# A change to a kernel

A Trainium2 kernel in raw Bass. Each change is traced through the code before it is run; then its result is given, and at the end why.

## The inputs

From the reference program:

~~~python
D_MODEL = 1024
BATCH = 1
SEQ = 1024
DEPTH = 1
HEAD_DIM = 64
NSA_HEADS = 8
NSA_KV_GROUPS = 2
NSA_HPG = NSA_HEADS // NSA_KV_GROUPS
NSA_WIDTH = NSA_HEADS * HEAD_DIM
CMP_BLOCK = 32
CMP_STRIDE = 16
SLC_BLOCK = 64
SLC_TOPK = 16
WIN = 512
FORCE_SCORE = 1.0e4
DIL_HEADS = 8
DIL_WIDTH = DIL_HEADS * HEAD_DIM
DIL_PATTERNS = ((128, 1), (512, 4), (2048, 16))
Q_BLOCK = 128
RMS_EPS = 1e-6
N_ALIBI_HEADS = NSA_HEADS + DIL_HEADS
C_NSA_Q = NSA_WIDTH
C_NSA_KV = 6 * NSA_KV_GROUPS * HEAD_DIM
C_NSA_GATE = 3 * NSA_HEADS
C_NSA_Z = NSA_WIDTH
C_DIL_QKV = 3 * DIL_WIDTH
C_DIL_Z = DIL_WIDTH
C_MERGE = 2 * D_MODEL
C_IN = C_NSA_Q + C_NSA_KV + C_NSA_GATE + C_NSA_Z + C_DIL_QKV + C_DIL_Z + C_MERGE
kernel_name = 'nsa_dilated_hybrid_block'
_drawn_inputs = setup_inputs
def setup_inputs(seed: int = 0) -> dict:
    key = jax.random.key(seed)
    ks = jax.random.split(key, 13)
    hd = HEAD_DIM
    def nrm(k, shape, scale):
        return jax.random.normal(k, shape, jnp.float32) * scale
    return {
        'x': nrm(ks[0], (BATCH, SEQ, D_MODEL), 1.0),
        'norm_g': 1.0 + nrm(ks[1], (DEPTH, D_MODEL), 0.05),
        'w_in': nrm(ks[2], (DEPTH, D_MODEL, C_IN), D_MODEL ** -0.5),
        'cmp_pos_k': nrm(ks[3], (DEPTH, CMP_BLOCK, hd), 0.1),
        'cmp_w1_k': nrm(ks[4], (DEPTH, CMP_BLOCK, hd, hd), (CMP_BLOCK * hd) ** -0.5),
        'cmp_w2_k': nrm(ks[5], (DEPTH, hd, hd), hd ** -0.5),
        'cmp_pos_v': nrm(ks[6], (DEPTH, CMP_BLOCK, hd), 0.1),
        'cmp_w1_v': nrm(ks[7], (DEPTH, CMP_BLOCK, hd, hd), (CMP_BLOCK * hd) ** -0.5),
        'cmp_w2_v': nrm(ks[8], (DEPTH, hd, hd), hd ** -0.5),
        'w_br_nsa': nrm(ks[9], (DEPTH, NSA_WIDTH, D_MODEL), NSA_WIDTH ** -0.5),
        'w_br_dil': nrm(ks[10], (DEPTH, DIL_WIDTH, D_MODEL), DIL_WIDTH ** -0.5),
        'w_out': nrm(ks[11], (DEPTH, D_MODEL, D_MODEL), D_MODEL ** -0.5),
        'final_g': 1.0 + nrm(ks[12], (D_MODEL,), 0.05),
    }
def setup_inputs(seed=0):
    import zlib
    import numpy as np
    out = dict(_drawn_inputs(seed))
    spreads = {}
    factors = {'norm_g': 3.587, 'cmp_pos_k': 8.0, 'cmp_w1_k': 3.6, 'cmp_w2_k': 3.553, 'cmp_pos_v': 5.347}
    for name, (base, spread) in spreads.items():
        noise = np.random.default_rng([zlib.crc32(name.encode()), seed]).standard_normal(out[name].shape)
        drawn = base * np.exp(spread * noise) if base else spread * noise
        out[name] = __import__('jax').numpy.asarray(drawn.astype(out[name].dtype))
    for name, factor in factors.items():
        out[name] = (out[name] * factor).astype(out[name].dtype)
    return out
~~~

## The kernel

This version passes the check below. Parts that the changes do not touch are left out, as marked.

~~~python
import concourse.bass as bass
from concourse import mybir
from contextlib import ExitStack
P = 128
D = 1024
T = 1024
NT = T // P
KT = D // P
DH = 64
NH = 8
NG = 2
HPG = NH // NG
CMP_BLOCK, CMP_STRIDE = 32, 16
NCMP = (T - CMP_BLOCK) // CMP_STRIDE + 1
CP = 64
WIN_TILES = 512 // P
AUG = 20
MROW = 96
KBR = 3
# ... lines 20 to 26 left out
C_GATE, C_ZN, C_DQ, C_DK, C_DV, C_ZD, C_MG = 1280, 1304, 1816, 2328, 2840, 3352, 3864
NGATE = 3 * NH
U_KSLC, U_KWIN, U_Q, U_DQ, U_DK = 0, 1, 2, 6, 10
NUNIT = 14
def program(nc, x, norm_g, w_in, pos_k, w1_k, w2_k, pos_v, w1_v, w2_v, w_br_nsa, w_br_dil, w_out, final_g,
            ident_in, masks_in, kaug_in, kaug_cmp_in, qaug_in, dil_log_in, out):
    f32, r32, b16 = mybir.dt.float32, mybir.dt.float32r, mybir.dt.bfloat16
# ... lines 34 to 41 left out
    qk_hi = nc.dram_tensor("qk_hi", (NUNIT, P, T), f32, kind="Internal").ap()
    qk_lo = nc.dram_tensor("qk_lo", (NUNIT, P, T), f32, kind="Internal").ap()
    v_dil = nc.dram_tensor("v_dil", (T, NH, 2, DH), f32, kind="Internal").ap()
    kaug = nc.dram_tensor("kaug", (2, MROW + 2 * KBR - DH, T), f32, kind="Internal").ap()
    qaug = nc.dram_tensor("qaug", (2 * NH, MROW - DH, T), f32, kind="Internal").ap()
    dil_log = nc.dram_tensor("dil_log", (2, 2, P, T), f32, kind="Internal").ap()
    top = ExitStack()
    with top:
        def sbuf(ctx, name, shape, dt=f32):
            return ctx.enter_context(nc.sbuf_tensor(name, shape, dt))
        def sem(ctx, name):
            return ctx.enter_context(nc.semaphore(name))
# ... lines 54 to 58 left out
        o_nsa = sbuf(top, "o_nsa", [P, NH // 2, T])
        xh = sbuf(top, "xh", [P, KT, T], r32)
        xl = sbuf(top, "xl", [P, KT, T], r32)
# ... lines 62 to 66 left out
        def log_parts(dve, dst, src, tmp, least, done, base):
# ... lines 68 to 73 left out
            log_step(dve, done, base + 3, nc.vector.tensor_scalar, dst, a.bitcast(bits), -127.0, LN2, ALU.add, ALU.mult)
            log_step(dve, done, base + 4, nc.vector.tensor_scalar, b, b, -1.5, None, ALU.add)
            log_step(dve, done, base + 5, nc.vector.tensor_scalar, c, b, LOG_POLY[LOG_DEGREE], None, ALU.mult)
        def log_polynomial(dve, dst, tmp, done, base):
            _, b, c = tmp
# ... lines 79 to 84 stand in the diff
        m_cmp, m_cmp_t = masks[:, 4 * P:4 * P + NT * CP], masks[0:CP, 4 * P + NT * CP:]
        v_nsa = sbuf(scope_v, "v_nsa", [P, NT, 2, NG, VS], r32)
        lgate = sbuf(scope_v, "lgate", [P, NT, KBR, NH])
        kc = sbuf(scope_v, "kc", [P, NG, 2, CP], r32)
        vc = sbuf(scope_v, "vc", [CP, NG, VS], r32)
# ... lines 90 to 97 stand in the diff
        evl = [sbuf(scope, f"evl{i}", [P, T], r32) for i in range(2)]
        src = sbuf(scope, "src", [P, 2, T])
        srcb = sbuf(scope, "srcb", [P, CMP_BLOCK, CP])
        w1bd = o_nsa[:, :, :].rearrange("p n (a e) -> p (n a) e", e=P)
        w2bd = sbuf(scope, "w2bd", [P, 2, P])
        posT = sbuf(scope, "posT", [P, 2, CMP_BLOCK])
        hid = sbuf(scope, "hid", [P, 2, CP])
        cth = sbuf(scope, "cth", [P, CP], r32)
        ctl = sbuf(scope, "ctl", [P, CP], r32)
# ... lines 107 to 112 left out
        junk = w1bd[:, 8:16, :].rearrange("p a b -> p (a b)")
        stat = sbuf(scope, "stat", [P, 4, NT])
        TU = [(C_KCMP, "src0"), (C_VCMP, "src1"), (C_KSLC, U_KSLC), (C_KWIN, U_KWIN)]
        TU += [(C_Q + P * i, U_Q + i) for i in range(4)]
        TD = [(C_DQ + P * i, U_DQ + i) for i in range(4)] + [(C_DK + P * i, U_DK + i) for i in range(4)]
# ... lines 118 to 124 stand in the diff
        for step in PLAN:
            piece0.append(a)
            use0.append(b)
            tun.append(c)
            spill.append(d)
# ... lines 130 to 135 left out
        s_const = sem(scope, "s_const")
        s_copy = sem(scope, "s_copy")
        s_aug = sem(scope, "s_aug")
        s_x = [sem(scope, f"s_x{i}") for i in range(2)]
        s_raw = [sem(scope, f"s_raw{i}") for i in range(NRAW)]
        s_w1 = sem(scope, "s_w1")
        s_cst = sem(scope, "s_cst")
        s_sq, s_ms, s_rt, s_ri, s_xs, s_xn = (sem(scope, n) for n in ("s_sq", "s_ms", "s_rt", "s_ri", "s_xs", "s_xn"))
        s_zero = sem(scope, "s_zero")
        s_blk = sem(scope, "s_blk")
        s_whi, s_wlo = sem(scope, "s_whi"), sem(scope, "s_wlo")
        s_mm = sem(scope, "s_mm")
        s_hi, s_lo = sem(scope, "s_hi"), sem(scope, "s_lo")
        s_sp = [sem(scope, f"s_sp{i}") for i in range(2)]
        s_kc = sem(scope, "s_kc")
        s_gel, s_tanh, s_hid = sem(scope, "s_gel"), sem(scope, "s_tanh"), sem(scope, "s_hid")
        s_pos = sem(scope, "s_pos")
        s_gate, s_log = sem(scope, "s_gate"), sem(scope, "s_log")
        block = nc.Block()
        with block:
# ... lines 156 to 165 left out
            def _(sp):
# ... lines 167 to 177 left out
                for i, step in enumerate(PLAN):
                    for view, q in pieces(i):
                        if p >= NRAW:
                            sp.wait_ge(s_wlo, p - NRAW + 1)
                        if step[0] == "t":
                            sp.dma_start(raw[p % NRAW][:, :].rearrange("p (k c) -> p k c", k=KT), view).then_inc(s_raw[p % NRAW], 16)
                        elif step[1] == 1:
                            sp.dma_start(raw[p % NRAW][:, :].rearrange("p (k c) -> p k c", k=2),
                                         w_in_v[:, 2 * q:2 * q + 2, C_DV:C_DV + 512]).then_inc(s_raw[p % NRAW], 16)
                        else:
                            dst = raw[p % NRAW][:, 0:2 * nwidth(0)].rearrange("p (k c) -> p k c", k=2)
# ... lines 189 to 194 stand in the diff
                    for q in range(NPIECE[step[0]]):
                        if (piece0[i] + q) % NRAW == p % NRAW:
                            count += 32 if step == ("n", 0) else 16
                        if piece0[i] + q == p:
                            return count
            def halves(i, buf_t, buf_n, q):
                step = PLAN[i]
# ... lines 202 to 207 left out
            def _(pool):
                pool.dma_start(masks[:, :], masks_in).then_inc(s_aug, 16)
                pool.dma_start(identr[:, :], ident_in).then_inc(s_aug, 16)
                for g in range(NG):
                    pool.dma_start(kc[DH:MROW + 2 * KBR, g, 1, :], kaug_cmp_in).then_inc(s_aug, 16)
# ... lines 213 to 223 left out
                for copy, given in ((kaug, kaug_in), (qaug, qaug_in), (dil_log, dil_log_in)):
                    pool.dma_start(copy, given).then_inc(s_copy, 16)
                ns = 0
                for i, step in enumerate(PLAN):
                    if step[0] == "t" and not isinstance(step[2], str):
                        pool.wait_ge(s_lo, use0[i] + 1)
                        pool.dma_start(qk_hi[step[2]], words(evh[ns % 2][:, :])).then_inc(s_sp[ns % 2], 16)
                        pool.dma_start(qk_lo[step[2]], words(evl[ns % 2][:, :])).then_inc(s_sp[ns % 2], 16)
                        ns += 1
                    if step == ("n", 1):
                        for n in range(NT):
                            pool.wait_ge(s_lo, use0[i] + n + 1)
                            pool.dma_start(v_dil[n * P:(n + 1) * P, :, 0, :],
                                           words(evh[ns % 2][:, 0:512]).rearrange("p (h d) -> p h d", d=DH)).then_inc(s_sp[ns % 2], 16)
                            pool.dma_start(v_dil[n * P:(n + 1) * P, :, 1, :],
                                           words(evl[ns % 2][:, 0:512]).rearrange("p (h d) -> p h d", d=DH)).then_inc(s_sp[ns % 2], 16)
                            ns += 1
                    if step == ("c", 0):
                        pool.wait_ge(s_mm, use0[i] + 1)
# ... lines 243 to 245 left out
                    if step == ("c", 1):
                        pool.wait_ge(s_lo, use0[i] + 1)
# ... lines 248 to 251 left out
                pool.wait_ge(s_sp[0], 16 * ns)
                pool.wait_ge(s_sp[1], 16 * ns)
                pool.wait_ge(s_kc, 96)
                pool.wait_ge(s_aug, 64)
                pool.wait_ge(s_copy, 48)
            @block.scalar
            def _(act):
                act.wait_ge(s_const, 16 * 2)
                nc.scalar.activation(identb[:, :], ident[:, :], ACT.Copy).then_inc(s_cst, 1)
# ... lines 261 to 267 left out
                for n in range(NT + 1):
                    if n < NT:
                        sumsq(n)
                    if n:
                        act.wait_ge(s_mm, n)
                        nc.scalar.activation(xh[:, :, (n - 1) * P:n * P], ps[:, (n - 1) % 4, :].rearrange("p (k t) -> p k t", k=KT),
                                             ACT.Copy).then_inc(s_hi, 1)
                def split(i):
                    step = PLAN[i]
                    for q in range(NPIECE[step[0]]):
                        p = piece0[i] + q
                        act.wait_ge(s_raw[p % NRAW], raw_count(p))
                        if step[0] == "t" and tun[i] >= 2:
                            before = max(j for j in range(i) if PLAN[j][0] == "t" and tun[j] == tun[i] - 2)
                            act.wait_ge(s_mm, use0[before] + 1)
                        if step == ("n", 1):
                            act.wait_ge(s_mm, use0[PLAN.index(("n", 0))] + NT)
                        s, h = halves(i, wth, wnh, q)
                        nc.scalar.activation(h, s, ACT.Copy).then_inc(s_whi, 1)
# ... lines 287 to 332 left out
            def _(dve):
# ... lines 334 to 348 left out
                def split(i):
                    for q in range(NPIECE[PLAN[i][0]]):
                        p = piece0[i] + q
                        dve.wait_ge(s_whi, p + 1)
                        s, h = halves(i, wth, wnh, q)
                        _, l = halves(i, wtl, wnl, q)
                        nc.vector.tensor_tensor(l, s, h.bitcast(f32), ALU.subtract).then_inc(s_wlo, 1)
                def evict(i):
# ... lines 357 to 380 left out
                    else:
# ... lines 382 to 396 left out
                        elif c == 1:
                            nc.vector.tensor_tensor(ctl[:, :], ps[:, u % 4, 0:CP], cth[:, :].bitcast(f32), ALU.subtract).then_inc(s_lo, 1)
                        else:
                            nc.vector.tensor_tensor(vc[:, :, DH:VS], ps[0:DH, u % 4, 0:P].rearrange("p (g d) -> p g d", g=NG),
                                                    vc[:, :, 0:DH].bitcast(f32), ALU.subtract).then_inc(s_lo, 1)
                def blocks(c):
                    if c == 1:
                        dve.wait_ge(s_mm, use0[PLAN.index(("c", 0))] + 1)
                    if c == 0:
                        dve.wait_ge(s_pos, 64)
                        dve.wait_ge(s_hi, use0[1] + 1)
                    a = src[:, c, :].rearrange("p (n s) -> p s n", s=CMP_STRIDE)
                    for r in range(2):
                        nc.vector.tensor_tensor(srcb[:, r * CMP_STRIDE:(r + 1) * CMP_STRIDE, 0:NCMP], a[:, :, r:r + NCMP],
                                                posT[:, c, r * CMP_STRIDE:(r + 1) * CMP_STRIDE].unsqueeze(2).to_broadcast([P, CMP_STRIDE, NCMP]),
                                                ALU.add).then_inc(s_blk, 1)
# ... lines 413 to 428 left out
            def _(pe):
# ... lines 430 to 433 left out
                for n in range(NT):
# ... lines 435 to 438 left out
                    last.then_inc(s_mm, 1)
                pe.wait_ge(s_lo, NT)
                for i, step in enumerate(PLAN):
                    if step[0] == "t":
# ... lines 443 to 445 left out
                        for half in range(2):
                            cols = slice(half * 512, half * 512 + 512)
# ... lines 448 to 451 left out
                        last.then_inc(s_mm, 1)
                    elif step[0] == "n":
                        pe.wait_ge(s_wlo, piece0[i] + 4)
                        w = nwidth(step[1])
                        for n in range(NT):
                            u = use0[i] + n
                            slot_free(u)
                            rows = slice(n * P, n * P + P)
# ... lines 460 to 463 left out
                            last.then_inc(s_mm, 1)
                    else:
# ... lines 466 to 478 left out
                        last.then_inc(s_mm, 1)
        scope.close()
        def attention(kind, o_t):
            nsa = kind == "nsa"
# ... lines 483 to 486 left out
            NQB = 2
            LAG = 4
            AFTER_M = 3
            LEAD, TAIL = (3, 5) if nsa else (2, 3)
            nbr = 3 if nsa else 1
# ... lines 492 to 502 stand in the diff
            res = sbuf(scope, f"{kind}_res", [P, T])
            negm = sbuf(scope, f"{kind}_negm", [P, 2, NT, nbr])
            sums = sbuf(scope, f"{kind}_sums", [P, 2, NT, nbr])
            lsum = sbuf(scope, f"{kind}_lsum", [P, NT * nbr])
            lg_tmp = [sbuf(scope, f"{kind}_lg{i}", [P, NT * nbr]) for i in range(3)]
            negl = sbuf(scope, f"{kind}_negl", [P, NT, nbr])
            negl2 = sbuf(scope, f"{kind}_negl2", [P, NT, 2 * nbr], r32)
            if not nsa:
                vd = [sbuf(scope, f"dil_v{i}", [P, NT, VS], r32) for i in range(2)]
                dlog_h = [sbuf(scope, f"dil_logh{i}", [P, NT * P], r32) for i in range(2)]
                dlog_l = [sbuf(scope, f"dil_logl{i}", [P, NEAR * P], r32) for i in range(2)]
            s_load = [sem(scope, f"{kind}_load{i}") for i in range(NQB)]
            s_vload = [sem(scope, f"{kind}_vload{i}") for i in range(2)]
            s_k = [sem(scope, f"{kind}_k{i}") for i in range(2)]
            s_dlog = [sem(scope, f"{kind}_dlog{i}") for i in range(2)]
            s_kaug = [sem(scope, f"{kind}_kaug{i}") for i in range(2)]
            s_s, s_ra, s_hi, s_lod, s_lop, s_pv, s_max, s_log, s_spl, s_ev, s_add, s_m = (
                sem(scope, f"{kind}_{n}") for n in ("s", "ra", "hi", "lod", "lop", "pv", "max", "log", "spl", "ev", "add", "m"))
            first, second = {}, {}
# ... lines 522 to 563 left out
            at = {e: i for i, e in enumerate(items)}
# ... lines 565 to 603 left out
            def scores_at(i, rows, c0, c1):
                b, first_col = bank[i]
                return psf[rows, b * 512 + c0 - first_col:b * 512 + c1 - first_col]
# ... lines 607 to 609 left out
            with block:
                @block.sync
                def _(sp):
                    def keys(i, u, rows, done, aug):
                        sp.dma_start(ka[i][0:DH, :].bitcast(f32), qk_hi[u, rows, :]).then_inc(done, 16)
                        sp.dma_start(ka[i][DH:P, :].bitcast(f32), qk_hi[u, rows, :]).then_inc(done, 16)
                        sp.dma_start(kb[i][0:DH, :].bitcast(f32), qk_lo[u, rows, :]).then_inc(done, 16)
# ... lines 617 to 622 stand in the diff
                        if h >= NQB:
# ... lines 624 to 639 stand in the diff
                                    sp.dma_start(dlog_h[i][:, :].bitcast(f32), dil_log[0, i]).then_inc(s_dlog[i], 16)
                                    sp.dma_start(dlog_l[i][:, :].bitcast(f32), dil_log[1, i, :, first_near:first_near + NEAR * P]).then_inc(s_dlog[i], 16)
                            if h >= 2:
                                sp.wait_ge(s_pv, p2_at[second[h - 2][-1]] + 1)
                            sp.dma_start(vd[b][:, :, :].bitcast(f32),
                                         v_dil[:, h, :, :].rearrange("(n p) a c -> p n (a c)", p=P)).then_inc(s_vload[b], 16)
                @block.gpsimd
                def _(pool):
                    def add(h):
                        rows = slice(h % 2 * DH, h % 2 * DH + DH)
                        pool.wait_ge(s_ev, 4 * h + 4)
                        if h:
                            pool.wait_ge(s_add, h)
                        if lows:
                            pool.wait_ge(s_lop, lows)
                        nc.gpsimd.tensor_tensor(o_t[rows, h // 2, :], o_t[rows, h // 2, :], res[rows, :], ALU.add).then_inc(s_add, 1)
                    lows = adds = 0
                    for i, e in enumerate(items):
                        for h, when in taken_before.items():
                            if when == i:
                                add(h)
                                adds += 1
                        if e[0] == "p2" and on_pool[p2_at[e]]:
# ... lines 663 to 671 left out
                            nc.gpsimd.tensor_tensor(pl[c % NHL][0:n, lo:hi], prob[c % NPR][0:n, lo:hi],
                                                    ph[c % NHL][0:n, lo:hi].bitcast(f32), ALU.subtract).then_inc(s_lop, 1)
                    add(NH - 1)
                @block.tensor
                def _(pe):
                    def scores(i, e):
                        if frees[i]:
                            pe.wait_ge(s_ra, frees[i])
                        if e[0] == "p1":
# ... lines 681 to 694 stand in the diff
                            kk = 2 * g + br if nsa else b
                            for c0, c1 in banks(0, k1 - k0):
                                keys = slice(k0 + c0, k0 + c1)
                                nc.tensor.matmul(scores_at(i, slice(0, P), c0, c1), q[0], ka[kk][:, keys], start=True, stop=False)
                                if nsa:
                                    marks = [(n * P - k0, n * P - k0 + P, identb[:, :], m_diag)]
                                    if br and n >= WIN_TILES:
# ... lines 702 to 710 left out
                                last = nc.tensor.matmul(scores_at(i, slice(0, P), c0, c1), q[1], kb[kk][0:DH + AUG, keys], start=False, stop=not marks)
                                for y, (x0, x1, one, mk) in enumerate(marks):
                                    last = nc.tensor.matmul(scores_at(i, slice(0, P), x0, x1), one, mk, start=False, stop=y == len(marks) - 1)
                            if nsa and br:
                                dst = scores_at(i, slice(0, P), k1 - k0, k1 - k0 + CP)
# ... lines 716 to 722 left out
                        else:
                            _, h, m, br = e
                            b, bq, g = h % 2, h % NQB, h // HPG
# ... lines 726 to 753 left out
                        last.then_inc(s_s, 1)
                    def values(e):
                        _, h, m, br = e
# ... lines 757 to 780 left out
                def _(act):
                    nmax = 0
                    def take(h):
                        act.wait_ge(s_pv, p2_at[second[h][-1]] + 1)
                        if h >= 2:
                            act.wait_ge(s_add, h - 1)
                        rows = slice(h % 2 * DH, h % 2 * DH + DH)
# ... lines 788 to 790 left out
                    for i in act_order:
# ... lines 792 to 795 left out
                        if e[0] == "p1":
                            _, h, n, br = e
                            k1 = (n + 1 - (max(0, n - WIN_TILES) if br else 0)) * P
# ... lines 799 to 804 left out
                        elif e[0] == "m":
                            act.wait_ge(s_s, i + 1)
                            nc.scalar.activation(qb[e[1] % NQB][MROW:krows, :], scores_at(i, slice(0, 2 * nbr), 0, T), ACT.Copy).then_inc(s_ra, 1)
                            act.wait_ge(s_ra, reads[i])
                            act.sem_inc(s_m, 1)
                        else:
                            _, h, m, br = e
# ... lines 812 to 814 left out
                            act.wait_ge(s_s, i + 1)
# ... lines 816 to 818 left out
                            nc.scalar.activation(prob[c % NPR][0:n, lo:hi], scores_at(i, slice(0, n), lo, hi), ACT.Exp).then_inc(s_ra, 1)
                    take(NH - 1)
                @block.vector
                def _(dve):
                    def parts(c):
                        _, h, m, br = p2s[c]
                        lo, hi = span(br, m)
                        n = CP if br == 2 else P
                        dve.wait_ge(s_ra, reads[at[p2s[c]]])
# ... lines 828 to 830 left out
                        if not on_pool[c]:
                            dve.wait_ge(s_hi, c + 1)
                            nc.vector.tensor_tensor(pl[c % NHL][0:n, lo:hi], prob[c % NPR][0:n, lo:hi],
                                                    ph[c % NHL][0:n, lo:hi].bitcast(f32), ALU.subtract).then_inc(s_lod, 1)
                    def finish(h, stage, nmax):
                        base = LOG * h + nsa
                        tmp = [t[:, :] for t in lg_tmp]
                        if stage == 0:
                            dve.wait_ge(s_ra, reads[at[first[h][-1]]])
# ... lines 840 to 845 left out
                        else:
                            n2 = negl2[:, :, :].rearrange("p n (b t) -> p n b t", t=2)
                            dve.wait_ge(s_log, base + sum(LOG_STEPS))
                            nc.vector.tensor_tensor(negl[:, :, :], negm[:, h % 2, :, :], lsum[:, :].rearrange("p (n b) -> p n b", b=nbr),
                                                    ALU.subtract).then_inc(s_spl, 1)
                            dve.wait_ge(s_spl, SPL * h + 1)
                            if nsa:
                                nc.vector.tensor_tensor(negl[:, :, :], negl[:, :, :], lgate[:, :, :, h], ALU.add).then_inc(s_spl, 1)
# ... lines 854 to 858 left out
                            nc.vector.tensor_tensor(n2[:, :, :, 1], negl[:, :, :], n2[:, :, :, 0].bitcast(f32), ALU.subtract).then_inc(s_spl, 1)
                    nmax, ready, summed, finishing = 0, [], None, None
                    for e in events:
                        if e[0] == "p1":
                            _, h, n, br = e
                            i = at[e]
                            k1 = (n + 1 - (max(0, n - WIN_TILES) if br else 0)) * P
                            nm = negm[:, h % 2, n, :]
                            dve.wait_ge(s_s, i + 1)
                            if e == first[h][0] and h >= 2:
                                dve.wait_ge(s_spl, SPL * (h - 1))
                            if br and n == 0:
                                nc.vector.tensor_reduce(nm[:, 2:3], scores_at(i, slice(0, P), k1, k1 + CP), AX.X, ALU.max, negate=True).then_inc(s_log, 1)
                                dve.wait_ge(s_log, LOG * h + 1)
                                nc.vector.tensor_scalar(nm[:, 2:3], nm[:, 2:3], -FLOOR, None, ALU.min).then_inc(s_max, 1)
                            elif br:
                                nc.vector.tensor_reduce(nm[:, 2:3], scores_at(i, slice(0, P), k1, k1 + CP), AX.X, ALU.max, negate=True).then_inc(s_max, 1)
                            nc.vector.tensor_reduce(nm[:, br:br + 1], scores_at(i, slice(0, P), 0, k1), AX.X, ALU.max, negate=True).then_inc(s_max, 1)
# ... lines 877 to 886 left out
                        if e[0] == "p1" and e == first[e[1]][-1]:
                            summed, finishing = e[1], (-1 if nsa else 0)
# ... lines 889 to 891 left out
        attention("nsa", o_nsa)
        scope_v.close()
        o_d = sbuf(top, "o_d", [P, NH // 2, T])
        raw_z = sbuf(top, "raw_z", [P, KT * P])
        s_raw_z = sem(top, "s_raw_z")
        attention("dil", o_d)
        scope = ExitStack()
        gh = sbuf(scope, "gh", [P, 2 * NH // 2, T], r32)
# ... lines 900 to 922 stand in the diff
        NZ = NH
        NM = 3 * KT
        NPC = NZ + NM + KT
        z_cols = [C_ZN + P * i for i in range(4)] + [C_ZD + P * i for i in range(4)]
        br_v = [w[0].rearrange("(k p) c -> p k c", p=P) for w in (w_br_nsa, w_br_dil)]
        wo_v = w_out[0].rearrange("(k p) e -> p k e", p=P)
        def m_step(i):
            return divmod(i - NZ, 3)
        def loads(i):
            return 2 if NZ <= i < NZ + NM and m_step(i)[1] == 2 else 1
        def raw_count(i):
            return 16 * sum(loads(j) for j in range(i % 3, i + 1, 3))
        def used(i):
            if i < NZ:
                return i + 1
            m, part = m_step(i)
            return NZ + 4 * m + (1, 2, 4)[part]
        block = nc.Block()
        with block:
            @block.sync
            def _(sp):
                for i in range(1, NPC):
                    dst = raw[i % 3][:, :].rearrange("p (k c) -> p k c", k=KT)
                    if i >= 3:
                        sp.wait_ge(s_wlo, i - 2)
                    if i < NZ:
                        sp.dma_start(dst, w_in_v[:, :, z_cols[i]:z_cols[i] + P]).then_inc(s_raw[i % 3], 16)
                    elif i < NZ + NM:
                        m, part = m_step(i)
                        if part < 2:
                            col = C_MG + part * D + m * P
                            sp.dma_start(dst, w_in_v[:, :, col:col + P]).then_inc(s_raw[i % 3], 16)
                        else:
                            for b in range(2):
# ... lines 957 to 963 stand in the diff
                    if n < 3:
                        sp.wait_ge(s_wlo, i - 2)
                    else:
                        sp.wait_ge(s_h, n - 2)
# ... lines 968 to 973 left out
                for i in range(2):
                    sp.wait_ge(s_st[i], 16 * NT // 2)
            @block.gpsimd
            def _(pool):
# ... lines 978 to 984 stand in the diff
            def _(act):
                def split(i):
                    act.wait_ge(s_raw[i % 3], raw_count(i))
                    if i < NZ + NM:
                        if i >= 2:
                            act.wait_ge(s_mm, used(i - 2))
                        dst = wth[i % 2][:, :, :].rearrange("p k c -> p (k c)")
                    else:
                        if i == NZ + NM:
                            act.wait_ge(s_mm, used(NZ + NM - 2))
                        dst = woh[:, i - NZ - NM, :]
                    nc.scalar.activation(dst, raw[i % 3][:, :], ACT.Copy).then_inc(s_whi, 1)
                split(0)
                for i in range(NZ):
                    split(i + 1)
                    act.wait_ge(s_mm, i + 1)
                    if i:
                        act.wait_ge(s_gf, i)
                    nc.scalar.activation(zg[:, 0, :], ps[:, i % 4, :], ACT.Silu).then_inc(s_zs, 1)
                    act.wait_ge(s_gf, i + 1)
                    nc.scalar.activation(gh[:, i, :], zg[:, 1, :], ACT.Copy).then_inc(s_gh, 1)
                for i in range(NZ, NZ + NM):
                    m, part = m_step(i)
                    split(i + 1)
                    if part < 2:
                        act.wait_ge(s_mm, used(i))
# ... lines 1011 to 1028 stand in the diff
                    nc.scalar.activation(junk, ot[n % 2][:, :], ACT.Square, accum_out=fstat[:, 0, n:n + 1]).then_inc(s_sq, 1)
                    act.wait_ge(s_ms, n + 1)
                    nc.scalar.activation(fstat[:, 2, n:n + 1], fstat[:, 1, n:n + 1], ACT.Sqrt).then_inc(s_rt, 1)
            @block.vector
            def _(dve):
                def split(i):
                    dve.wait_ge(s_whi, i + 1)
                    if i < NZ + NM:
                        hi, lo = (w[i % 2][:, :, :].rearrange("p k c -> p (k c)") for w in (wth, wtl))
# ... lines 1038 to 1043 stand in the diff
                    dve.wait_ge(s_zs, i + 1)
                    if i:
                        dve.wait_ge(s_gl, i)
                    o = o_nsa if i < 4 else o_d
                    nc.vector.tensor_tensor(zg[:, 1, :], o[:, i % 4, :], zg[:, 0, :], ALU.mult).then_inc(s_gf, 1)
# ... lines 1049 to 1071 stand in the diff
                        dve.wait_ge(s_st[n % 2], 16 * (n // 2))
                    nc.vector.tensor_tensor(ot[n % 2][:, :], ps[:, n % 4, :], raw[(NPC + n) % 3][:, :], ALU.add).then_inc(s_h, 1)
                    dve.wait_ge(s_sq, n + 1)
                    nc.vector.tensor_scalar(fstat[:, 1, n:n + 1], fstat[:, 0, n:n + 1], 1.0 / D, EPS, ALU.mult, ALU.add).then_inc(s_ms, 1)
                    dve.wait_ge(s_rt, n + 1)
# ... lines 1077 to 1080 left out
            def _(pe):
                def product(slot, w, ks, right_h, right_l):
                    for half in range(2):
                        cols = slice(half * 512, half * 512 + 512)
                        for k in ks:
                            nc.tensor.matmul(ps[:, slot, cols], wth[w][:, k, :], right_h[:, k, cols], start=(k == ks[0]), stop=False)
                            nc.tensor.matmul(ps[:, slot, cols], wth[w][:, k, :], right_l[:, k, cols], start=False, stop=False)
                            last = nc.tensor.matmul(ps[:, slot, cols], wtl[w][:, k, :], right_h[:, k, cols], start=False, stop=(k == ks[-1]))
                    last.then_inc(s_mm, 1)
# ... lines 1090 to 1094 left out
                for i in range(NZ, NZ + NM):
                    m, part = m_step(i)
                    pe.wait_ge(s_wlo, i + 1)
                    if part < 2:
                        if m:
                            pe.wait_ge(s_sg, 2 * (m - 1) + part + 1)
                        else:
                            pe.wait_ge(s_zs, NZ - 3 + part)
                        product(part, i % 2, range(KT), xh, xl)
                    else:
                        for b in range(2):
                            if m:
                                pe.wait_ge(s_y, 2 * (m - 1) + b + 1)
                            else:
                                pe.wait_ge(s_zs, NZ - 1 + b)
                                pe.wait_ge(s_gl, 4 * (b + 1))
                            product(2 + b, i % 2, range(4 * b, 4 * b + 4), gh, gl)
                for n in range(NT):
                    pe.wait_ge(s_ml, NMG * (n + 1))
                    if n < 2:
                        pe.wait_ge(s_sg, 2 * KT - 1 + n)
                    elif n < 4:
                        pe.wait_ge(s_y, 2 * KT - 3 + n)
                    else:
                        pe.wait_ge(s_h, n - 3)
                    for k in range(KT):
                        if n == 0:
                            pe.wait_ge(s_wlo, NZ + NM + k + 1)
                        for half in range(2):
                            cols = slice(half * 512, half * 512 + 512)
# ... lines 1125 to 1127 left out
                    last.then_inc(s_mm, 1)
        scope.close()
_INS = ['x', 'norm_g', 'w_in', 'cmp_pos_k', 'cmp_w1_k', 'cmp_w2_k', 'cmp_pos_v', 'cmp_w1_v', 'cmp_w2_v',
        'w_br_nsa', 'w_br_dil', 'w_out', 'final_g']
def constants():
# ... lines 1133 to 1149 left out
    def keys(at, branch):
        local, tile = at % P, at // P
        one = (tile[None, :] == np.arange(NT)[:, None]).astype(np.float32)
        ones = np.ones((2, at.size))
        rows = np.zeros((MROW + 2 * KBR - DH, at.size))
        rows[:AUG] = np.concatenate([ones, np.stack([local, local]), one, one])
        rows[MROW - DH + 2 * branch:MROW - DH + 2 * branch + 2] = 1.0
        return rows.astype(np.float32)
# ... lines 1158 to 1164 left out
    rows = []
# ... lines 1166 to 1170 left out
    return (np.eye(P, dtype=np.float32), masks, np.stack([keys(tt, 0), keys(tt, 1)]), keys(end, 2), np.stack(rows).astype(np.float32),
            np.stack(cut(dil_log)))
def kernel(**inputs):
# ... lines 1174 to 1179 left out
    given = [(name, _np.ascontiguousarray(inputs[name])) for name in _INS]
# ... lines 1181 to 1188 left out
~~~

## The check

Each version is built for the chip and then run in the instruction-level simulator with its race detector on. The run must end, and the outputs must be finite and agree with the reference within bounds. A version can fail by a data race, a semaphore race, a deadlock, NaN or inf, wrong values, a read of memory that it has not written, or a refusal by the build. The simulator fills memory that was never written with NaN and refuses most reads of bytes that still belong to an earlier tile. The race detector takes semaphore waits and drains, with what follows from them, as order. Queue order serves between TensorE's matmuls and transposes, except in the row-tile case below; on another engine it does not order a compute instruction's write after an earlier compute instruction's read, whatever the distance. It also counts as data races, when nothing orders them, two engines on one PSUM bank and 32-partition quadrant, reads included; two matmuls from different row tiles of one tiling mode into one bank and quadrant; and two Pool instructions in which different Q7 cores both read or both write the same 16 partitions, the cores being counted from each operand's start partition. A wait on an engine's compute instruction covers its earlier compute instructions. Most reads of SBUF or PSUM bytes last written under another tensor's name are refused, padding included.

## Change 1, to the kernel above

~~~diff
--- before.py
+++ after.py
@@ -79,6 +79,18 @@
             for k in range(LOG_DEGREE - 1, 0, -1):
                 log_step(dve, done, base + LOG_DEGREE - 1 - k, nc.vector.scalar_tensor_tensor, c, c, LOG_POLY[k], b, ALU.add, ALU.mult)
             log_step(dve, done, base + LOG_DEGREE - 1, nc.vector.scalar_tensor_tensor, dst, c, LOG_POLY[0], dst, ALU.add, ALU.add)
+        shared = [sbuf(top, f"shared{i}", [P, T], r32) for i in range(4)]
+        shared_w = [t[:, :].rearrange("p (k c) -> p k c", k=KT) for t in shared]
+        s_first = {kind: sem(top, f"s_first_{kind}") for kind in ("nsa", "dil")}
+        def load_first(sp, kind):
+            rows = slice(0, DH)
+            q, k = (U_Q, U_KSLC) if kind == "nsa" else (U_DQ, U_DK)
+            qa, qb, ka, kb = shared
+            for dst, given in ((qa[0:DH, :], qk_hi[q, rows, :]), (qb[0:DH, :], qk_hi[q, rows, :]), (qa[DH:P, :], qk_lo[q, rows, :]),
+                               (qb[DH:MROW, :], qaug[0 if kind == "nsa" else NH]),
+                               (ka[0:DH, :], qk_hi[k, rows, :]), (ka[DH:P, :], qk_hi[k, rows, :]), (kb[0:DH, :], qk_lo[k, rows, :]),
+                               (kb[DH:MROW + 2 * KBR, :], kaug[0])):
+                sp.dma_start(dst.bitcast(f32), given).then_inc(s_first[kind], 16)
         scope_v = ExitStack()
         masks = sbuf(scope_v, "masks", [P, 4 * P + NT * CP + T], b16)
         m_diag, m_win, m_diag_t, m_win_t = (masks[:, i * P:(i + 1) * P] for i in range(4))
@@ -90,8 +102,7 @@
         scope = ExitStack()
         NRAW = 3
         raw = [sbuf(scope, f"raw{i}", [P, KT * P]) for i in range(NRAW)]
-        wth = [sbuf(scope, f"wth{i}", [P, KT, P], r32) for i in range(2)]
-        wtl = [sbuf(scope, f"wtl{i}", [P, KT, P], r32) for i in range(2)]
+        wth, wtl = shared_w[0:2], shared_w[2:4]
         wnh = sbuf(scope, "wnh", [P, KT, 512], r32)
         wnl = sbuf(scope, "wnl", [P, KT, 512], r32)
         evh = [sbuf(scope, f"evh{i}", [P, T], r32) for i in range(2)]
@@ -118,7 +129,7 @@
         NN = (C_VSLC, 128), (C_VWIN, 128 + NGATE)
         PLAN = [("t",) + u for u in TU[0:4]] + [("c", 0)] + [("t",) + TU[4]] + [("c", 1)] + [("t",) + TU[5]]
         PLAN += [("c", 2)] + [("t",) + TU[6]] + [("c", 3)] + [("t",) + TU[7]] + [("n", 0)]
-        PLAN += [("t",) + u for u in TD[:-1]] + [("n", 1), ("t",) + TD[-1]]
+        PLAN += [("t",) + u for u in TD] + [("n", 1)]
         NPIECE = {"t": 1, "n": 4, "c": 0}
         NUSE = {"t": 1, "n": NT, "c": 1}
         piece0, use0, tun, spill, a, b, c, d = [], [], [], [], 0, NT, 0, 0
@@ -189,6 +200,11 @@
                             sp.dma_start(dst[:, :, 0:P], w_in_v[:, 2 * q:2 * q + 2, C_VSLC:C_VSLC + P]).then_inc(s_raw[p % NRAW], 16)
                             sp.dma_start(dst[:, :, P:], w_in_v[:, 2 * q:2 * q + 2, C_VWIN:C_VWIN + P + NGATE]).then_inc(s_raw[p % NRAW], 16)
                         p += 1
+                sp.wait_ge(s_mm, use0[-2] + 1)
+                sp.wait_ge(s_copy, 48)
+                for b in range(2):
+                    sp.wait_ge(s_sp[b], 16 * spill[-1])
+                load_first(sp, "nsa")
             def raw_count(p):
                 count = 0
                 for i, step in enumerate(PLAN):
@@ -492,11 +508,11 @@
             LOG = sum(LOG_STEPS) + nsa
             SPL = 3 + nsa
             krows = MROW + 2 * nbr
-            qa = [sbuf(scope, f"{kind}_qa{i}", [P, T], r32) for i in range(NQB)]
-            qb = [sbuf(scope, f"{kind}_qb{i}", [P, T], r32) for i in range(NQB)]
+            qa = [shared[0]] + [sbuf(scope, f"{kind}_qa{i}", [P, T], r32) for i in range(1, NQB)]
+            qb = [shared[1]] + [sbuf(scope, f"{kind}_qb{i}", [P, T], r32) for i in range(1, NQB)]
             nk = 4 if nsa else 2
-            ka = [sbuf(scope, f"{kind}_ka{i}", [P, T], r32) for i in range(nk)]
-            kb = [sbuf(scope, f"{kind}_kb{i}", [P, T], r32) for i in range(nk)]
+            ka = [shared[2]] + [sbuf(scope, f"{kind}_ka{i}", [P, T], r32) for i in range(1, nk)]
+            kb = [shared[3]] + [sbuf(scope, f"{kind}_kb{i}", [P, T], r32) for i in range(1, nk)]
             prob = [sbuf(scope, f"{kind}_prob{i}", [P, T]) for i in range(NPR)]
             ph = [sbuf(scope, f"{kind}_ph{i}", [P, T], r32) for i in range(NHL)]
             pl = [sbuf(scope, f"{kind}_pl{i}", [P, T], r32) for i in range(NHL)]
@@ -617,6 +633,9 @@
                         if aug is not None:
                             sp.dma_start(kb[i][DH:MROW + 2 * KBR, :].bitcast(f32), kaug[aug]).then_inc(s_kaug[i // 2 if nsa else i], 16)
                     for h in range(NH):
+                        if h == NH - 1 and nsa:
+                            sp.wait_ge(s_s, at[second[h - 1][-1]] + 1)
+                            load_first(sp, "dil")
                         if h == 2 and not nsa:
                             sp.dma_start(raw_z[:, :].rearrange("p (k c) -> p k c", k=KT), w_in_v[:, :, C_ZN:C_ZN + P]).then_inc(s_raw_z, 16)
                         b, bq = h % 2, h % NQB
@@ -624,16 +643,18 @@
                             sp.wait_ge(s_s, at[second[h - NQB][-1]] + 1)
                         rows = slice(b * DH, (b + 1) * DH)
                         u = (U_Q if nsa else U_DQ) + h // 2
-                        sp.dma_start(qa[bq][0:DH, :].bitcast(f32), qk_hi[u, rows, :]).then_inc(s_load[bq], 16)
-                        sp.dma_start(qb[bq][0:DH, :].bitcast(f32), qk_hi[u, rows, :]).then_inc(s_load[bq], 16)
-                        sp.dma_start(qa[bq][DH:P, :].bitcast(f32), qk_lo[u, rows, :]).then_inc(s_load[bq], 16)
-                        sp.dma_start(qb[bq][DH:MROW, :].bitcast(f32), qaug[(0 if nsa else NH) + h]).then_inc(s_load[bq], 16)
+                        if h:
+                            sp.dma_start(qa[bq][0:DH, :].bitcast(f32), qk_hi[u, rows, :]).then_inc(s_load[bq], 16)
+                            sp.dma_start(qb[bq][0:DH, :].bitcast(f32), qk_hi[u, rows, :]).then_inc(s_load[bq], 16)
+                            sp.dma_start(qa[bq][DH:P, :].bitcast(f32), qk_lo[u, rows, :]).then_inc(s_load[bq], 16)
+                            sp.dma_start(qb[bq][DH:MROW, :].bitcast(f32), qaug[(0 if nsa else NH) + h]).then_inc(s_load[bq], 16)
                         if nsa:
                             if h < NG:
-                                for br in range(2):
+                                for br in range(0 if h else 1, 2):
                                     keys(NG * h + br, U_KSLC + br, slice(h * DH, (h + 1) * DH), s_k[h], br)
                         else:
-                            keys(b, U_DK + h // 2, rows, s_load[b], 0 if h < 2 else None)
+                            if h:
+                                keys(b, U_DK + h // 2, rows, s_load[b], 0 if h == 1 else None)
                             if h == 0:
                                 for i in range(2):
                                     first_near = (NT - NEAR) * P if i == 0 else 0
@@ -681,14 +702,20 @@
                             _, h, n, br = e
                             b, bq, g = h % 2, h % NQB, h // HPG
                             if e == first[h][0]:
-                                pe.wait_ge(s_load[bq], 16 * (4 if nsa else 7) * (h // NQB + 1))
-                                if nsa and h % HPG == 0:
+                                if h == 0:
+                                    pe.wait_ge(s_first[kind], 16 * 8)
+                                else:
+                                    pe.wait_ge(s_load[bq], 16 * (4 if nsa else 7) * (h // NQB + bq))
+                                if nsa and h == HPG:
                                     pe.wait_ge(s_k[g], 16 * 6)
                                     pe.wait_ge(s_kaug[g], 32)
-                                if not nsa and h < 2:
+                                if not nsa and h == 1:
                                     pe.wait_ge(s_kaug[h], 16)
                                 if not nsa and h == 0:
                                     pe.wait_ge(s_dlog[0], 32)
+                            if nsa and e == first[0][1]:
+                                pe.wait_ge(s_k[0], 16 * 3)
+                                pe.wait_ge(s_kaug[0], 16)
                             q = qa[bq][:, n * P:(n + 1) * P], qb[bq][0:DH + AUG, n * P:(n + 1) * P]
                             k0 = max(0, n - WIN_TILES) * P if br else 0
                             k1 = (n + 1) * P
@@ -900,23 +927,21 @@
         gl = sbuf(scope, "gl", [P, 2 * NH // 2, T], r32)
         zg = sbuf(scope, "zg", [P, 2, T])
         raw = [raw_z] + [sbuf(scope, f"c_raw{i}", [P, KT * P]) for i in range(2)]
-        wth = [sbuf(scope, f"c_wth{i}", [P, KT, P], r32) for i in range(2)]
-        wtl = [sbuf(scope, f"c_wtl{i}", [P, KT, P], r32) for i in range(2)]
+        wth, wtl = shared_w[0:2], shared_w[2:4]
         ot = [sbuf(scope, f"ot{i}", [P, D]) for i in range(2)]
         fstat = sbuf(scope, "fstat", [P, 4, NT])
         sg = [o_nsa[:, i, :] for i in range(2)]
         fgb, junk = o_nsa[:, 0, :], o_nsa[:, 1, :]
         woh, wol = xh, xl
-        mhs = [gh[:, i, :].rearrange("p (k t) -> p k t", k=KT) for i in range(2)]
-        mls = [gl[:, i, :].rearrange("p (k t) -> p k t", k=KT) for i in range(2)]
+        mhs, mls = wth, wtl
         def merged(k):
             return o_nsa[:, 2 + k, :] if k < 2 else zg[:, k - 2, :] if k < 4 else o_d[:, k - 4, :]
-        merged_groups = ((0, 2, o_nsa[:, 2:4, :]), (2, 4, zg[:, :, :]), (4, 8, o_d[:, :, :]))
+        merged_groups = ((0, 2, o_nsa[:, 2:4, :]), (2, 4, zg[:, :, :]), (4, KT - 1, o_d[:, 0:3, :]), (KT - 1, KT, o_d[:, 3:4, :]))
         NMG = len(merged_groups)
         s_raw = [s_raw_z] + [sem(scope, f"c_raw{i}") for i in range(2)]
         s_whi, s_wlo, s_mm = (sem(scope, f"c_{n}") for n in ("whi", "wlo", "mm"))
         s_zs, s_gf, s_gh, s_gl = (sem(scope, f"z_{n}") for n in ("zs", "gf", "gh", "gl"))
-        s_sg, s_y, s_mrg = (sem(scope, f"m_{n}") for n in ("sg", "y", "mrg"))
+        s_sg, s_y, s_mrg, s_mrg_last = (sem(scope, f"m_{n}") for n in ("sg", "y", "mrg", "mrg_last"))
         s_st = [sem(scope, f"f_st{i}") for i in range(2)]
         s_fg, s_mh, s_ml, s_h, s_sq, s_ms, s_rt, s_ri, s_fin = (sem(scope, f"f_{n}") for n in (
             "fg", "mh", "ml", "h", "sq", "ms", "rt", "ri", "fin"))
@@ -957,7 +982,7 @@
                                 sp.dma_start(dst[:, 4 * b:4 * b + 4, :], br_v[b][:, :, m * P:(m + 1) * P]).then_inc(s_raw[i % 3], 16)
                     else:
                         sp.dma_start(raw[i % 3][:, :], wo_v[:, i - NZ - NM, :]).then_inc(s_raw[i % 3], 16)
-                sp.wait_ge(s_mrg, KT)
+                sp.wait_ge(s_mrg_last, 1)
                 sp.dma_start(fgb, final_g.rearrange("(a d) -> a d", a=1).partition_broadcast(P)).then_inc(s_fg, 16)
                 for n in range(NT):
                     i = NPC + n
@@ -978,7 +1003,7 @@
                 for i in range(NZ):
                     pool.wait_ge(s_gh, i + 1)
                     nc.gpsimd.tensor_tensor(gl[:, i, :], zg[:, 1, :], gh[:, i, :].bitcast(f32), ALU.subtract).then_inc(s_gl, 1)
-                for m in range(KT):
+                for m in range(KT - 1):
                     pool.wait_ge(s_y, 2 * (m + 1))
                     nc.gpsimd.tensor_tensor(merged(m), sg[0], sg[1], ALU.add).then_inc(s_mrg, 1)
             @block.scalar
@@ -1011,18 +1036,20 @@
                         if m:
                             act.wait_ge(s_mrg, m)
                         nc.scalar.activation(sg[part], ps[:, part, :], ACT.Sigmoid).then_inc(s_sg, 1)
+                def msplit(n, groups):
+                    if n:
+                        act.wait_ge(s_mm, NZ + 4 * KT + n - 1)
+                    for k0, k1, cols in groups:
+                        nc.scalar.activation(mhs[n % 2][:, k0:k1, :], cols[:, :, n * P:(n + 1) * P], ACT.Copy).then_inc(s_mh, 1)
+                act.wait_ge(s_mrg, KT - 1)
+                msplit(0, merged_groups[:-1])
                 for i in range(NZ + NM + 1, NPC):
                     split(i)
-                def msplit(n):
-                    if n == 0:
-                        act.wait_ge(s_mrg, KT)
-                    act.wait_ge(s_mm, NZ + 4 * KT + max(n - 1, 0))
-                    for k0, k1, cols in merged_groups:
-                        nc.scalar.activation(mhs[n % 2][:, k0:k1, :], cols[:, :, n * P:(n + 1) * P], ACT.Copy).then_inc(s_mh, 1)
-                msplit(0)
+                act.wait_ge(s_mrg_last, 1)
+                msplit(0, merged_groups[-1:])
                 for n in range(NT):
                     if n + 1 < NT:
-                        msplit(n + 1)
+                        msplit(n + 1, merged_groups)
                     act.wait_ge(s_h, n + 1)
                     if n:
                         act.wait_ge(s_sq, n)
@@ -1038,6 +1065,11 @@
                     else:
                         hi, lo = woh[:, i - NZ - NM, :], wol[:, i - NZ - NM, :]
                     nc.vector.tensor_tensor(lo, raw[i % 3][:, :], hi.bitcast(f32), ALU.subtract).then_inc(s_wlo, 1)
+                def msplit(n, g):
+                    k0, k1, cols = merged_groups[g]
+                    dve.wait_ge(s_mh, NMG * n + g + 1)
+                    nc.vector.tensor_tensor(mls[n % 2][:, k0:k1, :], cols[:, :, n * P:(n + 1) * P], mhs[n % 2][:, k0:k1, :].bitcast(f32),
+                                            ALU.subtract).then_inc(s_ml, 1)
                 split(0)
                 for i in range(NZ):
                     split(i + 1)
@@ -1049,23 +1081,25 @@
                 for i in range(NZ, NZ + NM):
                     m, part = m_step(i)
                     split(i + 1)
+                    if i == NZ + NM - 1:
+                        for g in range(NMG - 1):
+                            msplit(0, g)
                     if part == 2:
                         for b in range(2):
+                            if m == KT - 1:
+                                for j in range(NZ + NM + 1 + 3 * b, NZ + NM + 4 + 3 * b):
+                                    split(j)
                             dve.wait_ge(s_sg, 2 * m + b + 1)
                             dve.wait_ge(s_mm, NZ + 4 * m + 3 + b)
                             nc.vector.tensor_tensor(sg[b], ps[:, 2 + b, :], sg[b], ALU.mult).then_inc(s_y, 1)
-                for i in range(NZ + NM + 1, NPC):
-                    split(i)
-                def msplit(n):
-                    dve.wait_ge(s_mh, NMG * (n + 1))
-                    for k0, k1, cols in merged_groups:
-                        nc.vector.tensor_tensor(mls[n % 2][:, k0:k1, :], cols[:, :, n * P:(n + 1) * P], mhs[n % 2][:, k0:k1, :].bitcast(f32),
-                                                ALU.subtract).then_inc(s_ml, 1)
-                msplit(0)
+                dve.wait_ge(s_y, 2 * KT)
+                nc.vector.tensor_tensor(merged(KT - 1), sg[0], sg[1], ALU.add).then_inc(s_mrg_last, 1)
+                split(NPC - 1)
+                msplit(0, NMG - 1)
                 dve.wait_ge(s_fg, 16)
                 for n in range(NT):
-                    if n + 1 < NT:
-                        msplit(n + 1)
+                    for g in range(NMG if n + 1 < NT else 0):
+                        msplit(n + 1, g)
                     dve.wait_ge(s_mm, NZ + 4 * KT + n + 1)
                     dve.wait_ge(s_raw[(NPC + n) % 3], raw_count(NPC + n))
                     if n >= 2:
~~~

### Trace

1. The hunks, in order.
 - New top tensors `shared0..3`, views `shared_w`, semaphores `s_first`, and `load_first`, which issues 8 DMAs.
 - Phase 1 `wth`/`wtl` become views of `shared`.
 - `PLAN` ends with ("n",1).
 - The phase 1 SP tail waits on `s_mm`, `s_copy` and `s_sp`, then calls `load_first(sp,"nsa")`.
 - In attention, `qa[0]`, `qb[0]`, `ka[0]`, `kb[0]` are the shared tensors.
 - SP at h == 7 of nsa waits on `s_s` and calls `load_first(sp,"dil")`; head 0's own loads of `qa[0]`, `qb[0]`, `ka[0]` and `kb[0]` are removed.
 - PE waits use `s_first`, a new `s_load` count, and split `s_k[0]`/`s_kaug[0]` waits.
 - In the last phase `wth`/`wtl` are shared and `mhs`/`mls` alias them. There are four merged groups, the last merge moves to DVE with `s_mrg_last`, and `msplit` is reordered on ACT and DVE.

2. Space. Each shared tensor is 1024 × 4 B = 4 KiB per partition, so four take 16 KiB. Phase 1 drops four of 4 KiB, attention drops four, and the last phase drops four. The totals do not move. The tensor name stays the same across phases, so the foreign-name rule is not touched.

3. Phase 1 tail. `PLAN[-2]` is now the last TD step, so `s_mm >= use0[-2] + 1` means that PE has finished every "t" step. ("n",1) uses `wnh`/`wnl`. PE runs in `PLAN` order, and the DVE reads of `wth` precede the PE reads through `s_wlo`. Spilled "t" steps are TU[2..7] (6) and TD (8), 14 in all. Each adds 32 on its parity, so 7 × 32 = 224 = 16 × 14, matching `16 * spill[-1]` if `spill` counts the spills before the step; the assignment of `d` is left out. Could a v_dil spill on the same parity fill the count early? It reuses `evh[ns % 2]`, whose rewrite must follow the earlier spill; that eviction wait is left out. The three copies give `s_copy` 48. No fault is printed here.

4. Head 0 counts in nsa. `load_first` adds 8 × 16 = 128, and PE waits `16 * 8`. It fills rows 0:64 and 64:128 of `qa`, 0:64 and 64:96 of `qb`, all of `ka`, and 0:64 and 64:102 of `kb`. SP at h=0 still loads key index 1: three DMAs on `s_k[0]` (48) and one on `s_kaug[0]` (16). PE asks for exactly these at `first[0][1]`. At h=1, six on `s_k[1]` and two on `s_kaug[1]` match 96 and 32.

5. `s_load` counts. Buffer 0 is first loaded at h=2: 2//2 + 0 = 1. Buffer 1 at h=1 gives 0 + 1 = 1, and at h=7 gives 3 + 1 = 4. With 4 DMAs (nsa) or 7 (dil) per load these agree. `s_kaug[1]` in dil gets 16 at h=1. Closed.

6. The dil prefetch in nsa: does it overwrite bytes still read? Head 6 is the last user of `qa[0]`/`qb[0]`, and `ka[0]`/`kb[0]` serve group 0 and branch 0, heads 0 to 3. The wait `s_s >= at[second[6][-1]] + 1` covers PE's last such read. The source DRAM was complete at the end of phase 1. The overwrite is ordered.

7. The same lines, now for liveness. SP at h=7 executes, in order: `sp.wait_ge(s_s, at[second[h - 1][-1]] + 1)`, `load_first(sp, "dil")`, the old `second[h - NQB]` wait (head 5), then head 7's four loads on `s_load[1]`. Thus head 7's q arrives only after head 6's last second-pass scores. PE, at `first[7][0]`, waits `s_load[1] >= 16 * 4 * 4 = 256`. Without head 7's four DMAs `s_load[1]` holds 3 × 64 = 192. The question is whether `first[7][0]` stands before `second[6][-1]` in `items`.

8. The lines that build `items` (522 to 563) are left out; the printed users constrain them. The DVE's `finish(h, stage, ...)` is driven by `events`: at `first[h][-1]` it sets `finishing` to -1 for nsa, so the stages run at subsequent events. The "m" item and head h's "p2" items need that result, since "m" copies the negated log terms into `qb[...][MROW:krows]`, which p2 scores read. So work of another head may well fill the gap between `first[h][-1]` and m(h). For head 7 only `second[6]` items can fill it. The constants `LEAD, TAIL = (3, 5)` name such a lead and tail.

9. A cross-check: `negm` and `sums` have two copies by `h % 2`, and DVE at `first[h][0]` waits only `SPL * (h - 1)`, the finish of head h-2. The old SP wait for loading head h asks only for head h-2's scores. These fit a schedule in which head h's first pass runs amid head h-1's second pass. So `first[7][0]` precedes `second[6][-1]` in PE's stream.

10. The cycle then runs as follows. PE is in order and stops at `first[7][0]` with `s_load[1]` = 192 against 256. SP, the only issuer of those DMAs, stops until `s_s` reaches `at[second[6][-1]] + 1`, which needs a later PE item. At h=6 nothing similar occurs, since its wait names head 4. Nothing else raises either semaphore. This does not depend on timing.

11. Last phase, `wth[0]` as `mhs[0]`. NZ+NM = 32. Product i=30 uses `wth[0]`, and ACT waits `used(30)` = 8 + 28 + 2 = 38 before its sigmoid and so before `msplit(0, ...)`. i=31 uses `wth[1]`, which is written by `msplit(1)` after `s_mm >= 40`, equal to `used(31)`. Later `mhs` rewrites wait for PE's product n-1. `mls` follows through `s_mh`.

12. Merge and splits. ACT waits `s_mrg >= 7`, raised after DVE's m=6 pair, then writes three groups. DVE at i=31 has done `split(32)`, whose `s_whi` came from ACT's own i=31 trip. It then waits `s_mh` 1 to 3, splits 33 to 35 and 36 to 38, and later 39 = NPC-1. ACT issues 33 to 39 before waiting `s_mrg_last`, so no loop forms. The groups total 4, so `s_ml >= 4` holds for n=0. `fgb` and `junk` overlay `sg` only after `s_mrg_last`. Closed.

13. Weighing. The copies, counts and aliases close as far as printed, apart from the left-out spill lines. The one failure is the prefetch wait placed ahead of head 7's loads in steps 7 to 10. It would be met in the nsa attention, before the dil and output phases. It rests on an interleaved item order, inferred from the staged finish since the list itself is left out. The forecast is a deadlock between SP and PE.

Verdict before the run: it deadlocks (chance of passing: 14 in 100).

### Result

The version deadlocked.

~~~text
DeadlockException: Deadlock detected!
simulate(): machine quiescent with 15 timeline(s) still parked — deadlock:
  Core 0: PE waits for SP, SP waits for PE.
  Core 0: PE is stuck at I-4346 (Matmult, kernel.py:725): nsa_load1 (Sem135) is 192 and must be >= 256. SP I-2151 (DMACopy, kernel.py:647) would add 16, but comes 8 instructions after I-2142, where SP is stuck; 3 more instructions would add to it.
  Core 0: SP is stuck at I-2142 (DMACopy, kernel.py:93): nsa_s (Sem144) is 225 and must be >= 254. PE I-4350 (Matmult, kernel.py:740) would add 1, but comes 4 instructions after I-4346, where PE is stuck; 46 more instructions would add to it.
  Core 0: ACT is stuck at I-5561 (EventSemaphore, just before kernel.py:846): nsa_s (Sem144) is 225 and must be >= 227. PE I-4350 (Matmult, kernel.py:740) would add 1, but comes 4 instructions after I-4346, where PE is stuck; 46 more instructions would add to it.
  Core 0: DVE is stuck at I-6750 (EventSemaphore, just before kernel.py:903): nsa_s (Sem144) is 225 and must be >= 226. PE I-4350 (Matmult, kernel.py:
~~~

## Trying a fix

Step 10 names this cycle: PE at I-4346 needs `nsa_load1` 256 and has 192; SP at I-2142, inside `load_first(sp, "dil")`, needs `nsa_s` 254 and has 225. Head 7's loads must be issued before the prefetch's wait, which itself must stay.

~~~diff
--- before.py
+++ after.py
@@ -634,7 +634,4 @@
                             sp.dma_start(kb[i][DH:MROW + 2 * KBR, :].bitcast(f32), kaug[aug]).then_inc(s_kaug[i // 2 if nsa else i], 16)
                     for h in range(NH):
-                        if h == NH - 1 and nsa:
-                            sp.wait_ge(s_s, at[second[h - 1][-1]] + 1)
-                            load_first(sp, "dil")
                         if h == 2 and not nsa:
                             sp.dma_start(raw_z[:, :].rearrange("p (k c) -> p k c", k=KT), w_in_v[:, :, C_ZN:C_ZN + P]).then_inc(s_raw_z, 16)
@@ -653,4 +650,7 @@
                                 for br in range(0 if h else 1, 2):
                                     keys(NG * h + br, U_KSLC + br, slice(h * DH, (h + 1) * DH), s_k[h], br)
+                            if h == NH - 1:
+                                sp.wait_ge(s_s, at[second[h - 1][-1]] + 1)
+                                load_first(sp, "dil")
                         else:
                             if h:
~~~

Head 7's four DMAs now wait only for head 5's scores and bring `s_load[1]` to 256, so PE can reach `second[6][-1]` and release the prefetch. They write `qa[1]` and `qb[1]`, which the prefetch leaves alone. No count or space total moves. The dil counts and the last phase's aliases of `shared` have not yet run, so a second fault there is the main risk; the printed waits appear to order them. Chance of passing: 86 in 100.

The patched version passed the check.

The patched version passed, which confirms the cycle and bears out that the dil counts and the last phase's aliases hold under the check; it was not run on a chip. The patch cures the fault by order of issue: the wait and the prefetch stay, with no wait added. It gives up only the prefetch's place ahead of head 7's four loads. The end of the nsa `for h` loop would serve equally.

## Why change 1 failed

The deciding rule comes from code and message: SP passes its waits in order, and in the printed code only SP's own head loads raise `s_load[1]`. A load that the awaited PE item needs must therefore not stand behind that wait.

Before the change, SP met only the `second[h - NQB]` wait there, which for head 7 names head 5, so nothing tied head 7's loads to head 6's second pass.

A chip would hang too (not run), because neither wait can be met whatever the timing; the Trainium skill's page on debugging hangs lists an unsatisfiable set of semaphore waits as a cause.

The trace in hindsight. Steps 7 to 10 decided it. Steps 8 and 9 inferred from the staged finish that `first[7][0]` precedes the end of `second[6]`, as the lines building `items` are left out; the message settles that. Step 3 left open the omitted eviction wait and the assignment of `d`. The patched version keeps those lines and passed, so the check found no fault in them.

Step 11 says that rewrites "wait for PE's product n-1". That holds if n is the index of ACT's loop, which calls `msplit(n + 1, ...)`, and is false if n is the argument of `msplit`. `msplit(n, ...)` waits for `NZ + 4 * KT + n - 1`. For n = 2 that is 41, the count after product 0, so the product awaited is n-2. That is still enough for two buffers. The failing run did not reach the last phase; the patched version ran through it and passed.

To carry over. When a prefetch with a wait is put ahead of other loads on one queue, check whether the engine meant to satisfy that wait needs one of the later loads first, especially where one head's first pass overlaps the previous head's second pass.
